# A change to a kernel

A Trainium2 kernel in raw Bass. Each change is traced through the code before it is run; then its result is given, and at the end why.

## The inputs

From the reference program:

~~~python
D_MODEL = 1024
BATCH = 1
SEQ = 512
DEPTH = 2
GRID_W = 64
CTX_LEN = 256
HEAD_DIM = 64
N_HEADS = D_MODEL // HEAD_DIM
A_HEADS = 3 * N_HEADS // 8
A_KV = 2
B_HEADS = N_HEADS // 4
C_HEADS = N_HEADS - A_HEADS - B_HEADS
C_KV = 2
MIX_WIDTH = N_HEADS * HEAD_DIM
WINDOW = 128
A_BLOCK = 128
NA_KH = 8
NA_KW = 16
NA_QCOLS = 16
NA_SLAB = NA_QCOLS + NA_KW
C_BLOCK = 128
FFN_HIDDEN = ((8 * D_MODEL + 3 * 256 - 1) // (3 * 256)) * 256
ROPE_THETA = 10000.0
EPS = 1e-6
NEG_INF = -1e30
_IN_WIDTHS = (A_HEADS * HEAD_DIM, A_KV * HEAD_DIM, A_KV * HEAD_DIM,
              B_HEADS * HEAD_DIM, B_HEADS * HEAD_DIM, B_HEADS * HEAD_DIM,
              C_HEADS * HEAD_DIM, C_KV * HEAD_DIM, C_KV * HEAD_DIM)
IN_WIDTH = sum(_IN_WIDTHS)
IN_SPLIT_POINTS = tuple(int(v) for v in np.cumsum(_IN_WIDTHS)[:-1])
kernel_name = 'hymba_style_diffusion_hybrid_block'
_drawn_inputs = setup_inputs
def setup_inputs(seed: int = 0) -> dict:
    key = jax.random.key(seed)
    ks = jax.random.split(key, 17)
    f32 = jnp.float32
    def nrm(k, shape, s):
        return jax.random.normal(k, shape, f32) * s
    return {
        'x': nrm(ks[0], (BATCH, SEQ, D_MODEL), 1.0),
        'c': nrm(ks[1], (BATCH, D_MODEL), 1.0),
        'ctx': nrm(ks[2], (BATCH, CTX_LEN, D_MODEL), 1.0),
        'c_ctx': nrm(ks[3], (D_MODEL,), 1.0),
        'w_mod': nrm(ks[4], (DEPTH, D_MODEL, 6 * D_MODEL), 0.5 * D_MODEL ** -0.5),
        'b_mod': nrm(ks[5], (DEPTH, 6 * D_MODEL), 0.01),
        'norm_attn': 1.0 + nrm(ks[6], (DEPTH, D_MODEL), 0.01),
        'norm_ffn': 1.0 + nrm(ks[7], (DEPTH, D_MODEL), 0.01),
        'w_in': nrm(ks[8], (DEPTH, D_MODEL, IN_WIDTH), D_MODEL ** -0.5),
        'qk_norm': 1.0 + nrm(ks[9], (DEPTH, 6, HEAD_DIM), 0.01),
        'sink': nrm(ks[10], (DEPTH, A_HEADS), 0.5),
        'rpb': nrm(ks[11], (DEPTH, B_HEADS, 2 * NA_KH - 1, 2 * NA_KW - 1), 0.1),
        'w_out': nrm(ks[12], (DEPTH, MIX_WIDTH, D_MODEL), MIX_WIDTH ** -0.5),
        'w_gate': nrm(ks[13], (DEPTH, D_MODEL, FFN_HIDDEN), D_MODEL ** -0.5),
        'w_up': nrm(ks[14], (DEPTH, D_MODEL, FFN_HIDDEN), D_MODEL ** -0.5),
        'w_down': nrm(ks[15], (DEPTH, FFN_HIDDEN, D_MODEL), FFN_HIDDEN ** -0.5),
    }
def setup_inputs(seed=0):
    import zlib
    import numpy as np
    out = dict(_drawn_inputs(seed))
    spreads = {}
    factors = {'b_mod': 4.519, 'norm_attn': 8.0, 'norm_ffn': 8.0, 'qk_norm': 8.0, 'sink': 8.0, 'rpb': 8.0}
    for name, (base, spread) in spreads.items():
        noise = np.random.default_rng([zlib.crc32(name.encode()), seed]).standard_normal(out[name].shape)
        drawn = base * np.exp(spread * noise) if base else spread * noise
        out[name] = __import__('jax').numpy.asarray(drawn.astype(out[name].dtype))
    for name, factor in factors.items():
        out[name] = (out[name] * factor).astype(out[name].dtype)
    return out
~~~

## The kernel

This version passes the check below. Parts that the changes do not touch are left out, as marked.

~~~python
from contextlib import ExitStack
import numpy as np
import concourse.bass as bass
from concourse import mybir
F32 = mybir.dt.float32
I32 = mybir.dt.int32
F32R = mybir.dt.float32r
F16 = mybir.dt.float16
BF16 = mybir.dt.bfloat16
ALU = mybir.AluOpType
ACT = mybir.ActivationFunctionType
AX_X = mybir.AxisListType.X
P = 128
D = 1024
KT = D // P
LAT, CTX = 512, 256
TOK = LAT + CTX
DEPTH = 2
GRID_W, ROWS = 64, 8
HD = 64
FT = 22
CHUNKS = [8, 8, 6]
# ... lines 23 to 29 left out
MOD_FIRST = 2 * KT
N_START = 4
START_TILES = KT // N_START
N_ADD = KT - 2
FFN_GATE = 5 * KT
# ... lines 35 to 42 stand in the diff
    [("v", 0, None, (A0 + 512, A0 + 576)), ("k", 3, 1, (A0 + 384, A0 + 448))]
    + [("q", i, 0, (A0 + 64 * i, A0 + 64 * (i + 3))) for i in range(3)]
    + [("v", 1, None, (C0 + 512, C0 + 576)), ("k", 11, 5, (C0 + 384, C0 + 448))]
    + [("q", 8 + i, 4, (C0 + 64 * i, C0 + 64 * (i + 3))) for i in range(3)]
    + [("vb", i, None, (B0 + 512 + 128 * i, B0 + 576 + 128 * i)) for i in range(2)]
# ... lines 48 to 50 left out
N_QK = sum(w[0] != "v" for w, *_ in QKV)
O_V = [0, 0, 0, 2, 3, 1, 1, 1]
N_ROPE = sum(w in "qk" for w, *_ in QKV)
QK_UNITS = [j for j, (w, *_) in enumerate(QKV) if w[0] != "v"]
N_LOCAL = sum(w in ("kb", "qb") for w, *_ in QKV)
# ... lines 56 to 61 left out
def attention_steps(layer):
    out = []
    def latent(group, q0, kt, v0, o0):
        for i in range(3):
            for half in range(2):
                for qb in range(4):
                    lo, hi = (max(qb - 1, 0), min(qb + 2, 4)) if group == "A" else (0, 4)
                    vs = [v0 + 128 * t + 64 * half for t in [4, 5] + list(range(lo, hi))]
                    out.append(dict(group=group, q=Q_HEAD[q0 + i][half], k=K_HEAD[kt][half], q0=128 * qb, k0=128 * lo,
                                    local=128 * (hi - lo), v=vs, qt=qb, o=(o0 + i) * 128 + 64 * half,
                                    head=i + 3 * half, qb=qb, lo=lo))
    def context(o):
        for t in range(2):
            for half in range(2):
                if o < 3:
                    g, q, k, v0, hd = "A", o, 3, V_AT[0] + 512, o + 3 * half
                elif o < 5:
# ... lines 79 to 81 left out
                out.append(dict(group=g, q=Q_HEAD[q][half], k=K_HEAD[k][half], q0=LAT + 128 * t, k0=0, local=0,
                                v=[v0 + 64 * half, v0 + 128 + 64 * half], qt=4 + t,
                                o=o * 128 + 64 * half, head=hd, qb=None, lo=0))
# ... lines 85 to 115 left out
    before = [p for p in STEPS[:g] if p["layer"] == s["layer"]][-2:]
# ... lines 117 to 119 left out
    return sum(what(s) for s in STEPS[:g])
# ... lines 121 to 148 left out
BANK_AT = {item: i for i, item in enumerate(BANKS)}
def trunk(nc, x, c, ctx, c_ctx, w_mod, b_mod, norm_attn, norm_ffn, w_in, qk_norm, sink, rpb, w_out,
# ... lines 151 to 153 left out
    with ExitStack() as stack:
        at = [(nc.sbuf_base + 63) // 64 * 64]
        def place(name, shape, dt, where=None):
            size = (2 if dt in (F16, BF16) else 4) * int(np.prod(shape[1:]))
            addr = at[0] if where is None else where
            if where is None:
                at[0] += (size + 63) // 64 * 64
            return nc.alloc_sbuf_tensor_at(name, shape, dt, offset=addr)
        def sem(name):
            return stack.enter_context(nc.semaphore(name))
# ... lines 164 to 186 left out
        weight_sum = place("weight_sum", [P, 2 * FT], F32)
        weight_bits = place("weight_bits", [P, 2], F32)
        weight_scale = place("weight_scale", [P, 3, 2 * FT], F32)
        vecs = place("vecs", [P, P + N_ROWS], F32)
        silu_c = place("silu_c", [P, 2 * KT], F32)
# ... lines 192 to 213 left out
        b0 = at[0]
# ... lines 215 to 217 left out
        window32 = place("window32", [P, 2, P], F32, b0 + 45056)
        inv_row = [place(f"inv_row{i}", [12, P], F32, b0 + 46080 + i * 512) for i in range(2)]
        for i, where in enumerate((a0, b0 + 24576, b0 + 47104, b0)):
            mod_start[i] = place(f"mod_start{i}", [P, 8, 4 * P], F32, where)
        c0 = at[0]
        o = place("o", [P, 6, D], F32)
        hidden = place("hidden", [P, 2, 8, TOK], F32R, b0)
        tokens = place("tokens", [P, 6, D], F32, b0)
        raw_q = [place(f"raw_q{i}", [P, TOK], F32, (c0, c0 + 3072, b0 + 40960)[i]) for i in range(3)]
        q_n = [place(f"q_n{i}", [P, LAT], F32, c0 + 6144 + i * 2048) for i in range(2)]
        q_raw = [place(f"q_raw{i}", [P, TOK], F32, c0 + 10240 + i * 3072) for i in range(2)]
        q_sin = place("q_sin", [P, LAT], F32, c0 + 16384)
        q_split = [place(f"q_split{i}", [P, 2, TOK], F16, c0 + 18432 + i * 3072) for i in range(2)]
# ... lines 231 to 238 stand in the diff
        pair_raw = [place(f"pair_raw{i}", [P, 2, 8, P], F32, where)
                    for i, where in enumerate((b0, b0 + 15360, a0 + 40960, c0 + 14336))]
        pair_w = [place(f"pair_w{i}", [P, 2, 2, 8, P], F16, where)
                  for i, where in enumerate((b0 + 30720, b0 + 39936, a0 + 24576, a0 + 32768))]
        zeros = place("zeros", [P, 1, 64], F32, c0)
        rows_v = place("rows_v", [P, P], F32, c0 + 256)
        rows_c = place("rows_c", [N_ROWS, P], F32, c0 + 768)
        rows_s = place("rows_s", [N_ROWS, P], F32, c0 + 1280)
        assert at[0] <= nc.sbuf_usable_end, (at[0], nc.sbuf_usable_end)
        acc = [stack.enter_context(nc.psum_tensor(f"acc{i}", [P, 1024], F32)) for i in range(2)]
        side = stack.enter_context(nc.psum_tensor("side", [P, 1024], F32))
        small = stack.enter_context(nc.psum_tensor("small", [P, 512], F32))
        mod_ps = stack.enter_context(nc.psum_tensor("mod_ps", [P, 512], F32))
# ... lines 252 to 258 left out
        mod_start_in = [sem(f"mod_start_in{i}") for i in range(N_START)]
        ident_in = sem("ident_in")
        ssq_done, mod_row_ready, mod_turned = sem("ssq_done"), sem("mod_row_ready"), sem("mod_turned")
        q_turned, q_row, silu_split = sem("q_turned"), sem("q_row"), sem("silu_split")
        mod_taken = sem("mod_taken")
# ... lines 264 to 270 stand in the diff
        filled, zeros_set = sem("filled"), sem("zeros_set")
        pair_in = [sem(f"pair_in{i}") for i in range(4)]
        weight_sq, weight_ps, scale_bits, weight_scaled = sem("weight_sq"), sem("weight_ps"), sem("scale_bits"), sem("weight_scaled")
        weight_hi, weight_mul, pair_ready = sem("weight_hi"), sem("weight_mul"), sem("pair_ready")
        scale_back = sem("scale_back")
# ... lines 276 to 309 left out
        def u_gate(l, ch):
            return u_out(l) + KT + sum(2 * n + KT for n in CHUNKS[:ch])
        def u_down(l, ch):
            return u_gate(l, ch) + 2 * CHUNKS[ch]
        def u_pair(l, f, s):
            ch = sum(f >= sum(CHUNKS[:c + 1]) for c in range(len(CHUNKS)))
            return u_gate(l, ch) + 2 * (f - sum(CHUNKS[:ch])) + s
        ring = []
        for ll in range(DEPTH):
            ring += [(u_in(ll) + j, 2) for j in range(16)]
            ring += [(u_mod(n), 1) for n in range(len(ATTN_MOD) if ll == 0 else 0)]
            ring += [(u_out(ll) + j, 6) for j in range(KT)]
# ... lines 322 to 344 left out
        def _(sp):
# ... lines 346 to 375 left out
            def load_mod(n):
                ll, m = ATTN_MOD[n]
# ... lines 378 to 391 left out
            def inv_from_dram(l, j):
# ... lines 393 to 401 left out
                for half in range(2):
                    src = bass.AP(inv_dram.tensor, (i % 2) * 2 * TOK + half * w, [[0, 64], [1, w]])
                    sp.dma_start(inv_b[i % 2][64 * half:64 * half + 64, 0:w], src).then_inc(inv_in[i % 2], 16)
            def stack_up(l, j):
                if j not in QK_UNITS:
                    return
                kind, t, _, _ = QKV[j]
# ... lines 409 to 421 left out
            for l in range(DEPTH):
# ... lines 423 to 481 left out
                def load_pair(f):
                    if f < 2:
                        sp.wait_ge(ot_ps, l * KT + 1)
                    elif f < 4:
                        sp.wait_ge(unit_done, u_out(l) + KT)
                    else:
                        sp.wait_ge(pair_ready, 2 * (l * FT + f - 1))
                    for s, w in enumerate((w_gate, w_up)):
                        sp.dma_start(pair_raw[home(f)][:, s, :, :],
                                     w[l, :, f * P:f * P + P].rearrange("(k p) n -> p k n", p=P)).then_inc(pair_in[home(f)], 16)
                def load_down(ch, j):
                    u, n, f0 = u_down(l, ch) + j, CHUNKS[ch], sum(CHUNKS[:ch])
                    sp.wait_ge(split_ready, ring_of[u] - 1)
                    sp.dma_start(raw_w[u % 2][:, 0:n, :],
                                 w_down[l, f0 * P:(f0 + n) * P, P * j:P * j + P].rearrange("(k p) n -> p k n", p=P)
                                 ).then_inc(raw_in[u % 2], 16)
                for j in range(0 if l == 0 else 2, KT):
                    load_out(j)
                    if j in (2, 3):
                        load_pair(j - 2)
                for ch, n in enumerate(CHUNKS):
# ... lines 503 to 515 stand in the diff
            sp.wait_ge(out_in, 64)
        @block.gpsimd
        def _(pool):
            pool.memset(ones[:, :], 1.0).then_inc(filled, 1)
            pool.memset(eps[:, :], EPS).then_inc(filled, 1)
            pool.memset(zeros[:, :, :], 0.0).then_inc(zeros_set, 1)
            def split(u, n):
# ... lines 523 to 526 left out
                pool.tensor_scalar(split_w[slot][:, 0, 0:n, :], raw_w[slot][:, 0:n, :], 1.0, 0.0,
                                   ALU.mult, ALU.add).then_inc(hi_w, 1)
# ... lines 529 to 531 left out
            for l in range(DEPTH):
                def rope_cos(j):
# ... lines 534 to 540 left out
                    pool.tensor_tensor(q_raw[qi % 2][:, 0:LAT], q_n[i % 2][:, :], cos[:, :], ALU.mult).then_inc(q_cos_ready, 1)
# ... lines 542 to 551 left out
                def bias_tables(h, i):
# ... lines 553 to 557 left out
                    if i == 0:
                        pool.tensor_scalar(wide[:, h, :, :], wide[:, h, :, :], score_scale[:, 1, 3 * l + 1:3 * l + 2], 0.0,
                                           ALU.mult, ALU.add).then_inc(bias_x8, 1)
                        return
                    pool.wait_ge(bias_x8, l * 4 + h + 1)
                    pool.tensor_tensor(bias[h][:, i - 1, :].rearrange("p (c r) -> p r c", r=ROWS),
                                       wide[:, h, :, BIAS_AT[i - 1]:BIAS_AT[i - 1] + 32],
                                       columns[:, i - 1:i, :].broadcast_to((P, ROWS, 32)), ALU.add
                                       ).then_inc(bias_ready, 1)
                def minus_top(g):
                    s, i = STEPS[g], g - LAYER_STEPS[l][0]
                    gi = 3 * l + "ABC".index(s["group"])
                    pool.wait_ge(top, g + 1)
                    pool.tensor_scalar(stat[:, 1, i:i + 1], stat[:, 0, i:i + 1], score_scale[:, 2, gi:gi + 1], SHIFT, ALU.mult,
                                       ALU.add).then_inc(neg_top, 1)
                def take_output(k):
                    gk = k + sum(N_GROUPS[:l])
# ... lines 575 to 584 left out
                    if s["local"]:
                        pool.tensor_tensor(o[:, 0:4, s["o"]:s["o"] + HD], o_sum[gk % 2][:, :, :], r, ALU.mult).then_inc(o_ready, 1)
                    else:
                        pool.tensor_tensor(o[:, 4:6, s["o"]:s["o"] + 2 * HD].rearrange("p t (h d) -> p t h d", h=2),
                                           o_sum[gk % 2][:, :, :].rearrange("p (t h) d -> p t h d", h=2),
                                           r.rearrange("p (t h) d -> p t h d", h=2), ALU.mult).then_inc(o_ready, 1)
# ... lines 591 to 607 left out
                def split_pair(f, s):
                    n = 2 * (l * FT + f) + s
                    raw, w = pair_raw[home(f)][:, s, :, :], pair_w[home(f)]
                    pool.wait_ge(weight_hi, n + 1)
                    pool.tensor_scalar(raw, raw, weight_scale[:, 1, 2 * f + s:2 * f + s + 1], 0.0, ALU.mult, ALU.add
                                       ).then_inc(weight_mul, 1)
                    pool.wait_ge(weight_mul, n + 1)
# ... lines 615 to 622 stand in the diff
                    f0 = sum(CHUNKS[:ch])
                    for f in range(f0 + 2, f0 + n):
                        split_pair(f, 0)
# ... lines 626 to 634 stand in the diff
            pe.wait_ge(ident_in, 16)
            pe.transpose(small[:, 0:P], rows_v[:, :], ident[:, :])
            pe.transpose(small[:, P:P + N_ROWS], rows_c[:, :], ident[0:N_ROWS, 0:N_ROWS]).then_inc(vec_ps, 1)
            pe.wait_ge(x_in, 16)
            pe.wait_ge(ctx_in, 16)
            for k in range(KT):
                if k >= 2:
                    pe.wait_ge(xt_act if k % 2 == 0 else xt_dve, k // 2)
                for t in range(6):
                    mm = pe.transpose(acc[k % 2][:, P * t:P * t + P], tokens[:, t, P * k:P * k + P], ident[:, :])
                mm.then_inc(xt_ps, 1)
            pe.wait_ge(rows_ready, 1)
            pe.transpose(side[:, 0:N_ROWS], rows_s[:, :], ident[0:N_ROWS, 0:N_ROWS]).then_inc(scale_ps, 1)
            def free_bank(item):
# ... lines 649 to 654 left out
                elif c < len(ATTN_MOD):
# ... lines 656 to 658 left out
            def modulation(n):
# ... lines 660 to 670 left out
                for part in range(2):
                    for k in range(KT):
                        mm = pe.matmul(ps[0:4, 0:P], silu4[:, k, :], split_w[u % 2][:, part, k, :],
                                       start=(part == 0 and k == 0), stop=(part == 1 and k == KT - 1))
                mm.then_inc(unit_done, 1)
            def first_modulations(i):
# ... lines 677 to 679 left out
                elif i:
                    pe.wait_ge(mod_rows_ready, i - 1 if i == 2 else i)
                ps = acc[1][0:2, 512:1024] if i == 1 else small[0:2, :]
                for k in range(KT):
                    mm = pe.matmul(ps, silu_c[:, k::KT], mod_start[i][:, k, :],
                                   start=(k == 0), stop=(k == KT - 1))
                mm.then_inc(mod_start_done, 1)
            def turn_first_modulations(i):
# ... lines 688 to 690 left out
                for a in range(2 * START_TILES):
                    mm = pe.transpose(mod_ps[:, 2 * a:2 * a + 2], mod_rows[:, 512 * i + P * a:512 * i + P * a + P], ident[0:2, 0:2])
                mm.then_inc(mod_first, 1)
            def sum_squares(nu, w):
# ... lines 695 to 701 left out
                for t in range(w // P):
                    mm = pe.matmul(side[:, TOK + t:TOK + t + 1], sq[(KT - 1) % 2][:, P * t:P * t + P], ones[:, 0:1],
                                   start=False, stop=(t == w // P - 1))
                mm.then_inc(ssq_done, 1)
            def spread_inverse(nu, w):
                pe.wait_ge(inv_ready, nu + 1)
                for t in range(w // P):
                    mm = pe.matmul(side[:, P * t:P * t + P], norm_inv[:, t:t + 1].broadcast_to((P, P)), ident[:, :],
                                   start=True, stop=True)
                mm.then_inc(inv_spread, 1)
            def dense_tile(slot, weights, k, n, moving, w):
                for part in (0, 1, 2):
                    for a, b in ((0, 512), (512, TOK))[:1 if w == LAT else 2]:
                        mm = pe.matmul(acc[slot][:, a:b], weights[:, part == 2, k, :],
                                       moving[:, part == 1, k, a:b],
                                       start=(k == 0 and part == 0), stop=(k == n - 1 and part == 2))
                if k == n - 1:
                    mm.then_inc(unit_done, 1)
# ... lines 720 to 739 left out
            for l in range(DEPTH):
# ... lines 741 to 759 left out
                def after_copy(j):
                    if not 0 <= j < 16:
                        return
                    kind, t, _, _ = QKV[j]
# ... lines 764 to 766 left out
                    if kind[0] == "v":
                        pe.wait_ge(qkv_copied, l * 16 + j + 1)
                        src = raw_q[j % 3]
                        if kind == "v":
                            for i in range(6):
                                mm = pe.transpose(side[:, P * i:P * i + P], src[:, P * i:P * i + P], ident[:, :])
                        else:
# ... lines 774 to 777 left out
                            for i in range(2):
                                mm = pe.transpose(mod_ps[:, 256 + P * i:256 + P * i + P], src[:, LAT + P * i:LAT + P * i + P], ident[:, :])
                        mm.then_inc(v_ps, 1)
                    else:
# ... lines 782 to 785 left out
                        tiles = 6 if kind[0] == "k" else width(l) // P
# ... lines 787 to 790 left out
                        for t in range(tiles):
                            c = t
                            mm = pe.matmul(mod_ps[:, c:c + tiles + 1:tiles], sq[slot][:, P * t:P * t + P],
                                           pair_ones[:, 0:P:64], start=True, stop=True)
                        mm.then_inc(q_ssq, 1)
# ... lines 796 to 802 left out
                def after_norm(j):
# ... lines 804 to 809 left out
                    pe.matmul(small[:, 0:LAT], swap[:, :], q_n[i % 2][:, :], start=True, stop=True).then_inc(q_swapped, 1)
# ... lines 811 to 831 left out
                def score(g):
# ... lines 833 to 850 left out
                    at_ = s["base"]
# ... lines 852 to 854 left out
                    while done < s["local"]:
                        size = min(256 - at_ % 256, s["local"] - done)
                        pieces.append((at_, s["k0"] + done, size, done // P))
                        at_, done = at_ + size, done + size
                    for at_, k0, size, first in pieces:
# ... lines 860 to 862 left out
                        mm = pe.matmul(out_, q, ks[:, s["k"], 1, k0:k0 + size], start=False, stop=not masks)
                        for b, which in masks:
                            a = at_ + P * (b - first)
                            mm = pe.matmul(acc[g % 2][:, a:a + P], ident16[:, :], window[:, which, :],
                                           start=False, stop=b == masks[-1][0])
                    mm.then_inc(scores, 1)
                def turn(g):
# ... lines 870 to 872 left out
                    for c, (a, b) in enumerate(s["chunks"], c0_):
# ... lines 874 to 876 left out
                        for t in range(a, b, P):
                            mm = pe.transpose(turned_at[BANK_AT["p", c] % 3][:, t - a:t - a + P], prob[g % 3][:, 1 + t:1 + t + P], ident[:, :])
                        mm.then_inc(prob_ps, 1)
                def weigh(g):
# ... lines 881 to 886 left out
                    if i % 4 == 0 and i:
                        pe.wait_ge(o_summed, sum(N_GROUPS[:l]) + i // 4)
                    at_ = 128 * (i % 4)
                    for t, vc in enumerate(s["v"]):
                        pe.matmul(small[:, at_:at_ + 128], prob_t[g % 4][:, 0, P * t:P * t + P], v[:, 2 * vc:2 * vc + 128],
                                  start=(t == 0), stop=False)
                        mm = pe.matmul(small[:, at_:at_ + HD], prob_t[g % 4][:, 1, P * t:P * t + P], v[:, 2 * vc:2 * vc + HD],
                                       start=False, stop=(t == len(s["v"]) - 1))
                    mm.then_inc(o_ps, 1)
# ... lines 896 to 911 left out
                pe.wait_ge(o_ready, sum(N_GROUPS[:l + 1]))
                def outputs_to_features(m):
                    if m >= 2:
                        pe.wait_ge(ot_lo, l * KT + m - 1)
                    for t in range(n_t):
                        mm = pe.transpose((side, acc[1])[m % 2][:, P * t:P * t + P], o[:, t, P * m:P * m + P], ident[:, :])
                    mm.then_inc(ot_ps, 1)
# ... lines 919 to 936 left out
                sum_squares(2 * l + 1, width(l))
                spread_inverse(2 * l + 1, width(l))
                for ch, n in enumerate(CHUNKS):
                    f0 = sum(CHUNKS[:ch])
                    pe.wait_ge(resid, 32 * l + KT * (ch + 1) - 1)
# ... lines 942 to 951 stand in the diff
                        n = l * FT + f
                        for s, drained in ((0, silu_done), (1, prod_done)):
                            pe.wait_ge(pair_ready, 2 * n + s + 1)
                            if n:
                                pe.wait_ge(drained, n)
                            if s == 1:
                                pe.wait_ge(resid, 32 * l + KT * (ch + 1))
# ... lines 959 to 961 left out
                    for f in range(f0, f0 + n):
                        if f == 0:
                            pe.wait_ge(pair_ready, 2 * (l * FT + 1))
                            if l:
                                pe.wait_ge(silu_done, l * FT)
                                pe.wait_ge(prod_done, l * FT)
                            pe.wait_ge(resid, 32 * l + KT)
                            dense_pair([pair_w[home(0)][:, s, :, :, :] for s in range(2)], act16, width(l), act_tile)
                        else:
# ... lines 971 to 978 stand in the diff
                            pe.wait_ge(hid_lo, l * FT + f0 + (n - 1 if k == 0 else n))
                    for j in range(KT):
                        u = u_down(l, ch) + j
# ... lines 982 to 987 stand in the diff
                    pe.wait_ge(y_act if t % 2 == 0 else y_dve, t // 2)
                for k in range(KT):
                    mm = pe.transpose(acc[t % 2][:, P * k:P * k + P], x_t[:, k, P * t:P * t + P], ident[:, :])
                mm.then_inc(y_ps, 1)
        @block.scalar
        def _(sc):
# ... lines 994 to 996 left out
            for half in range(2):
                sc.dma_start(rows_c[2 * KT:N_ROWS, 64 * half:64 * half + 64], qk_norm.rearrange("l g d -> (l g) d")
# ... lines 999 to 1005 left out
            sc.activation(silu_c[:, :], vecs[:, P:P + 2 * KT], ACT.Silu).then_inc(silu_c_ready, 1)
# ... lines 1007 to 1009 left out
            def squares(nu, w, ready, between=None):
                for k in range(KT):
# ... lines 1012 to 1014 left out
                    if k == 0:
                        if nu % 2:
                            sc.wait_ge(q_normed, N_QK * (nu // 2 + 1))
                        elif nu:
                            sc.wait_ge(scaled_ready, nu * KT)
                    elif k >= 3:
                        sc.wait_ge(ssq_part, nu * N_ADD + k - 2)
                    elif nu % 2:
                        sc.wait_ge(q_ssq, N_QK * (nu // 2 + 1))
                    elif nu:
# ... lines 1025 to 1043 left out
            for l in range(DEPTH):
# ... lines 1045 to 1093 left out
                for j in range(16):
                    take_root(j - 1)
                    if j < 16:
                        kind, t, _, _ = QKV[j]
# ... lines 1098 to 1135 left out
                def take_modulation(n):
# ... lines 1137 to 1139 left out
                    if n:
                        ll, m = ATTN_MOD[n - 1]
# ... lines 1142 to 1180 left out
                def square_pair(f):
                    loads = sum(home(p) == home(f) for p in range(f + 1)) + l * sum(home(p) == home(f) for p in range(FT))
                    for s in range(2):
                        sc.wait_ge(pair_in[home(f)], 32 * loads)
                        if l or f or s:
                            sc.wait_ge(weight_sq, 2 * (l * FT + f) + s)
                        sc.activation(squares_out[:, :], pair_raw[home(f)][:, s, :, :].rearrange("p k n -> p (k n)"), ACT.Square,
                                      accum_out=weight_sum[:, 2 * f + s:2 * f + s + 1]).then_inc(weight_sq, 1)
                def round_pair(f):
                    sc.wait_ge(weight_scaled, l * FT + f + 1)
                    if f >= 4:
                        sc.wait_ge(unit_done, u_pair(l, f - 2, 1) + 1)
                    elif f >= 2:
# ... lines 1194 to 1197 left out
                def first_pairs(k):
                    if k in (1, 2):
                        square_pair(k - 1)
                    if k in (4, 5):
                        round_pair(k - 4)
# ... lines 1203 to 1223 stand in the diff
                            round_pair(f + 2)
            for t in range(0, 4, 2):
                sc.wait_ge(y_ps, t + 1)
                sc.activation(tokens[:, t, :], acc[0][:, :], ACT.Copy).then_inc(y_act, 1)
        @block.vector
        def _(ve):
# ... lines 1230 to 1232 left out
            ve.tensor_copy(vecs[:, :], small[:, 0:P + N_ROWS]).then_inc(vec_ready, 1)
# ... lines 1234 to 1237 left out
            ve.tensor_scalar(row_max[0:N_ROWS, 1:2], row_max[0:N_ROWS, 0:1], 2.0 ** -11, 2.0 ** -30, ALU.mult, ALU.max).then_inc(scale_step, 1)
# ... lines 1239 to 1242 left out
            ve.tensor_scalar(rows_s[:, :], ones[0:N_ROWS, :], row_max[0:N_ROWS, 2:3], None, ALU.mult).then_inc(rows_ready, 1)
# ... lines 1244 to 1248 left out
            def modulations(i):
                two = dict(s=2, a=2)
# ... lines 1251 to 1253 left out
                ve.tensor_tensor(mod[:, 0, 0:MOD_FIRST, :].rearrange("p (s k) a -> p s k a", s=2)[:, :, k0:k1, :], ps, b,
                                 ALU.add).then_inc(mod_ready, 1)
                ve.wait_ge(mod_ready, i + 1)
                g = vecs[:, 48 + k0:48 + k1].rearrange("p (m a) -> p m a", a=1).broadcast_to((P, START_TILES, 2))
                ve.scalar_tensor_tensor(out=gain[:, 0, 0, k0:k1, :], in0=mod[:, 0, KT + k0:KT + k1, :], scalar=1.0, in1=g,
                                        op0=ALU.add, op1=ALU.mult).then_inc(gain_ready, 1)
                ve.wait_ge(gain_ready, i + 1)
            def gains(l, which):
                m0, n = KT * (1 + 3 * which), 1 if (l, which) == (1, 1) else 2
                g = vecs[:, 64 * l + 48 + KT * which:64 * l + 56 + KT * which].rearrange("p (m a) -> p m a", a=1).broadcast_to((P, KT, n))
                ve.scalar_tensor_tensor(out=gain[:, l, which, :, 0:n], in0=mod[:, l, m0:m0 + KT, 0:n], scalar=1.0, in1=g,
                                        op0=ALU.add, op1=ALU.mult).then_inc(gain_ready, 1)
            ve.wait_ge(vec_ready, 1)
            ve.wait_ge(silu_c_ready, 1)
            by_k = silu_c[:, :].rearrange("p (b k) -> p k b", b=2)
# ... lines 1269 to 1271 left out
            ve.tensor_tensor(fold[:, :], ident[0:4, 0:2], ident[0:4, 2:4], ALU.add).then_inc(silu_split, 1)
            def add_square(nu, k, w):
# ... lines 1274 to 1276 left out
                ve.tensor_tensor(inv[:, 0:w], inv[:, 0:w], sq[k % 2][:, 0:w], ALU.add).then_inc(ssq_part, 1)
            for k in range(1, KT - 1):
                add_square(0, k, TOK)
            def finish_scales():
# ... lines 1281 to 1286 left out
                ve.scalar_tensor_tensor(out=isig, in0=pairs[:, :, 0:1], scalar=1.0 / SCALE, in1=pairs[:, :, 1:2],
                                        op0=ALU.mult, op1=ALU.mult).then_inc(scale_ready, 1)
# ... lines 1289 to 1291 left out
                ve.tensor_scalar(score_scale[:, 2, :], score_scale[:, 0, :], -1.0, None, ALU.mult).then_inc(scale_ready, 1)
                for l in range(DEPTH):
                    ve.tensor_scalar(sinks[:, 6 * l:6 * l + 6], sinks[:, 6 * l:6 * l + 6], score_scale[:, 1, 3 * l:3 * l + 1], None,
                                     ALU.mult).then_inc(sinks_ready, 1)
                g = vecs[:, P + 2 * KT:P + N_ROWS]
                ve.tensor_tensor(g, g, q_scale[:, 2 * KT:N_ROWS], ALU.mult).then_inc(scale_ready, 1)
# ... lines 1298 to 1339 left out
            for l in range(DEPTH):
                w = width(l)
                normed(2 * l, l, TOK)
                def take_values(j):
                    if not 0 <= j < 16:
                        return
                    kind, t, grp, _ = QKV[j]
                    slot = (u_in(l) + j) % 2
                    if kind[0] == "v":
# ... lines 1349 to 1354 left out
                        for b_, e_, ps in pieces:
                            mm = ve.tensor_copy(out_[:, b_:e_, 0, :], ps[:, 0:(e_ - b_) * HD].rearrange("p (b d) -> p b d", d=HD))
                        mm.then_inc(v_hi, 1)
                        ve.wait_ge(v_hi, l * 4 + i + 1)
                        for b_, e_, ps in pieces:
                            mm = ve.tensor_tensor(out_[:, b_:e_, 1, :], ps[:, 0:(e_ - b_) * HD].rearrange("p (b d) -> p b d", d=HD),
                                                  out_[:, b_:e_, 0, :], ALU.subtract)
                        mm.then_inc(v_ready, 1)
# ... lines 1363 to 1371 left out
                def norm_tile(j):
                    if not 0 <= j < 16 or QKV[j][0][0] == "v":
                        return
                    kind, t, grp, _ = QKV[j]
# ... lines 1376 to 1388 left out
                    if kind in "qk":
# ... lines 1390 to 1392 left out
                        ve.scalar_tensor_tensor(out=q_n[r % 2][:, :], in0=raw[:, 0:LAT], scalar=g, in1=inv_[:, 0:LAT],
                                                op0=ALU.mult, op1=ALU.mult).then_inc(q_normed, 1)
                    else:
                        rc = dict(r=ROWS)
                        ve.wait_ge(q_ready, l * N_ROPE + rope_before(j))
                        ve.scalar_tensor_tensor(out=staged[:, 0:LAT].rearrange("p (c r) -> p c r", **rc),
                                                in0=raw[:, 0:LAT].rearrange("p (r c) -> p c r", **rc), scalar=g,
                                                in1=inv_[:, 0:LAT].rearrange("p (r c) -> p c r", **rc),
                                                op0=ALU.mult, op1=ALU.mult).then_inc(q_normed, 1)
                        ve.wait_ge(q_normed, i + 1)
                        ve.sem_inc(t_ready, 1)
                def largest(j):
# ... lines 1405 to 1413 left out
                    ve.tensor_scalar(v_scale[:, i, 1:2], v_max[:, i, 0:1], 2.0 ** -14, 2.0 ** -60, ALU.mult, ALU.max).then_inc(v_step, 1)
# ... lines 1415 to 1424 left out
                def rotate(j):
                    if not 0 <= j < 16 or QKV[j][0] not in "qk":
                        return
                    kind, t, _, _ = QKV[j]
# ... lines 1429 to 1432 left out
                    ve.tensor_tensor(q_sin[:, :], small[:, 0:LAT], sin[:, :], ALU.mult).then_inc(q_sin_ready, 1)
# ... lines 1434 to 1436 left out
                    ve.tensor_tensor(q_raw[i % 2][:, 0:LAT], q_raw[i % 2][:, 0:LAT], q_sin[:, :], ALU.add).then_inc(q_ready, 1)
                    ve.wait_ge(q_ready, r + 1)
                    ve.sem_inc(t_ready, 1)
# ... lines 1440 to 1449 left out
                def top_of(g):
# ... lines 1451 to 1456 left out
                    if s["bias"]:
                        var = VARIANT[s["qb"]]
                        ve.wait_ge(bias_ready, 12 * l + 3 * s["head"] + 3)
                        part = acc[g % 2][:, CTX:CTX + 256]
                        ve.tensor_tensor(part, part, bias[s["head"]][:, var, :], ALU.add).then_inc(biased, 1)
# ... lines 1462 to 1464 left out
                def minus_top(g):
# ... lines 1466 to 1468 left out
                    ve.tensor_scalar(stat[:, 1, i:i + 1], stat[:, 0, i:i + 1], score_scale[:, 2, gi:gi + 1], SHIFT, ALU.mult,
                                     ALU.add).then_inc(neg_top, 1)
# ... lines 1471 to 1476 left out
                def sum_outputs(k):
# ... lines 1478 to 1484 left out
                    ve.tensor_reduce(o_sum[gk % 2][:, :, :], small[:, :].rearrange("p (s h d) -> p s d h", s=4, h=2), AX_X,
                                     ALU.add).then_inc(o_summed, 1)
# ... lines 1487 to 1514 left out
                ve.tensor_reduce(act_scale[:, l, 0:1], act_bound[:, 0:2 * nb * KT], AX_X, ALU.add).then_inc(bound_step, 1)
                def scale_activations():
# ... lines 1517 to 1521 left out
                    ve.tensor_scalar(back, act_bound[:, 0:1], 2.0 ** 50, 2.0 ** -63, ALU.mult, ALU.max).then_inc(act_scaled, 1)
# ... lines 1523 to 1525 left out
                    ve.tensor_scalar(ffn_gain, ffn_gain, scale, None, ALU.mult).then_inc(act_scaled, 1)
                    ve.tensor_scalar(ffn_shift, ffn_shift, scale, None, ALU.mult).then_inc(act_scaled, 1)
                def scale_weights(f):
# ... lines 1529 to 1533 left out
                    ve.tensor_scalar(weight_scale[:, 0, cols], weight_bits[:, :], 2.0 ** 50, 2.0 ** -63, ALU.mult, ALU.max
                                     ).then_inc(scale_back, 1)
                    ve.wait_ge(scale_back, n + 1)
                    ve.tensor_scalar(weight_scale[:, 2, cols], weight_scale[:, 0, cols], act_scale[:, l, 1:2], None, ALU.mult)
                    ve.reciprocal(weight_scale[:, 1, cols], weight_scale[:, 0, cols]).then_inc(weight_scaled, 1)
                for m in range(KT):
                    vs = v_scale[:, 4 * l + O_V[m], 1:2]
                    ve.wait_ge(ot_hi, l * KT + m + 1)
                    if m in (3, 4):
                        i = ve.scalar_tensor_tensor(out=act[:, 1, m, 0:LAT].rearrange("p (r c) -> p c r", r=ROWS),
                                                    in0=(side, acc[1])[m % 2][:, 0:LAT].rearrange("p (c r) -> p c r", r=ROWS), scalar=vs,
                                                    in1=act[:, 0, m, 0:LAT].rearrange("p (r c) -> p c r", r=ROWS).bitcast(F32),
                                                    op0=ALU.mult, op1=ALU.subtract)
                        if w == TOK:
                            i = ve.scalar_tensor_tensor(out=act[:, 1, m, LAT:TOK], in0=(side, acc[1])[m % 2][:, LAT:TOK], scalar=vs,
                                                        in1=act[:, 0, m, LAT:TOK].bitcast(F32), op0=ALU.mult, op1=ALU.subtract)
                    else:
                        i = ve.scalar_tensor_tensor(out=act[:, 1, m, 0:w], in0=(side, acc[1])[m % 2][:, 0:w], scalar=vs,
                                                    in1=act[:, 0, m, 0:w].bitcast(F32), op0=ALU.mult, op1=ALU.subtract)
# ... lines 1553 to 1564 left out
                for ch, n in enumerate(CHUNKS):
                    f0 = sum(CHUNKS[:ch])
                    def product(f):
                        n = l * FT + f
# ... lines 1569 to 1572 left out
                        ve.scalar_tensor_tensor(out=prod[:, 0:w], in0=acc[1][:, 0:w], scalar=weight_scale[:, 2, 2 * f + 1:2 * f + 2],
                                                in1=silu_g[:, 0:w], op0=ALU.mult, op1=ALU.mult).then_inc(prod_done, 1)
                        if f + 2 < FT:
                            scale_weights(f + 2)
                        ve.wait_ge(hid_hi, n + 1)
                        ve.tensor_tensor(hidden[:, 1, f - f0, 0:w], prod[:, 0:w],
                                         hidden[:, 0, f - f0, 0:w].bitcast(F32), ALU.subtract).then_inc(hid_lo, 1)
                    def add_late(i):
                        ll, m, tiles, streams = LATE[i]
                        ve.wait_ge(mod_sum, i + 1)
                        ve.tensor_tensor(mod[:, ll, m:m + tiles, 0:streams], small[:, 0:4].rearrange("p (a b) -> p a b", b=streams),
                                         vecs[:, 64 * ll + m:64 * ll + m + tiles].rearrange("p (m a) -> p m a", a=1
# ... lines 1585 to 1623 stand in the diff
                        residual(j % 2, x_t[:, j, :], l, mod[:, l, 5 * KT + j, :], w)
            for t in range(1, 4, 2):
                ve.wait_ge(y_ps, t + 1)
                ve.tensor_copy(tokens[:, t, :], acc[1][:, :]).then_inc(y_dve, 1)
N_ROWS = 2 * KT + DEPTH * 6
# ... lines 1629 to 1652 left out
_INS = ['x', 'c', 'ctx', 'c_ctx', 'w_mod', 'b_mod', 'norm_attn', 'norm_ffn', 'w_in', 'qk_norm', 'sink', 'rpb',
# ... lines 1654 to 1668 left out
~~~

## The check

Each version is built for the chip and then run in the instruction-level simulator with its race detector on. The run must end, and the outputs must be finite and agree with the reference within bounds. A version can fail by a data race, a semaphore race, a deadlock, NaN or inf, wrong values, a read of memory that it has not written, or a refusal by the build. The simulator fills memory that was never written with NaN and refuses most reads of bytes that still belong to an earlier tile. The race detector takes semaphore waits and drains, with what follows from them, as order. Queue order serves between TensorE's matmuls and transposes, except in the row-tile case below; on another engine it does not order a compute instruction's write after an earlier compute instruction's read, whatever the distance. It also counts as data races, when nothing orders them, two engines on one PSUM bank and 32-partition quadrant, reads included; two matmuls from different row tiles of one tiling mode into one bank and quadrant; and two Pool instructions in which different Q7 cores both read or both write the same 16 partitions, the cores being counted from each operand's start partition. A wait on an engine's compute instruction covers its earlier compute instructions. Most reads of SBUF or PSUM bytes last written under another tensor's name are refused, padding included.

## Change 1, to the kernel above

~~~diff
--- before.py
+++ after.py
@@ -35,8 +35,10 @@
 ATTN_MOD = [(0, m) for m in range(MOD_FIRST, FFN_GATE)]
 LATE = ([(0, m, 2, 2) for m in range(FFN_GATE, N_MOD, 2)] + [(1, m, 2, 2) for m in range(0, MOD_FIRST, 2)]
         + [(1, m, 4, 1) for m in range(MOD_FIRST, N_MOD, 4)])
+LATE_HALVES = [(i, h) for i, late in enumerate(LATE) for h in range(late[2] // 2)]
 N_LATE_GATE = KT // 2
-LATE_STEPS = [KT * streams for *_, streams in LATE]
+LATE_AT = [f for f in range(FT) if f not in (6, 14)]
+LATE_STEPS = [KT * 2] * len(LATE)
 UNITS_PER_LAYER = 16 + KT + sum(2 * n + KT for n in CHUNKS)
 A0, B0, C0 = 0, 640, 1408
 QKV = (
@@ -231,8 +233,8 @@
         scaled = [place(f"scaled{i}", [P, TOK], F32, c0 + 16384 + i * 3072) for i in range(2)]
         scaled_ffn = [place(f"scaled_ffn{i}", [P, TOK], F32, c0 + 8192 + i * 3072) for i in range(2)]
         mod_rows = place("mod_rows", [2, MOD_FIRST * P], F32, c0 + 2048)
-        mod_chunk = place("mod_chunk", [P, 8, 4 * P], F32, b0 + 49152)
-        mod_acc = place("mod_acc", [P, 4 * P], F32, c0 + 6144)
+        mod_chunk = [place(f"mod_chunk{i}", [P, 8, 2 * P], F32, b0 + 49152 + i * 8192) for i in range(2)]
+        mod_acc = [place(f"mod_acc{i}", [P, 4 * P], F32, c0 + 6144 + i * 2048) for i in range(2)]
         silu_g = place("silu_g", [P, TOK], F32, c0)
         prod = place("prod", [P, TOK], F32, c0 + 3072)
         squares_out = place("squares_out", [P, 8 * P], BF16, c0 + 22528)
@@ -264,7 +266,8 @@
         inv_out = [sem(f"inv_out{i}") for i in range(2)]
         inv_in = [sem(f"inv_in{i}") for i in range(2)]
         mod_start_done, mod_rows_ready, mod_first = sem("mod_start_done"), sem("mod_rows_ready"), sem("mod_first")
-        mod_chunk_in, mod_step, mod_sum, mod_late = sem("mod_chunk_in"), sem("mod_step"), sem("mod_sum"), sem("mod_late")
+        mod_chunk_in = [sem(f"mod_chunk_in{i}") for i in range(2)]
+        mod_half, mod_step, mod_sum, mod_late = sem("mod_half"), sem("mod_step"), sem("mod_sum"), sem("mod_late")
         vecs_in = sem("vecs_in")
         wide_in = sem("wide_in")
         out_in = sem("out_in")
@@ -503,13 +506,10 @@
                     f0 = sum(CHUNKS[:ch])
                     for f in range(f0 + 2, f0 + n):
                         load_pair(f)
-                    load_down(ch, 0)
-                    load_down(ch, 1)
-                    if f0 + n < FT:
-                        load_pair(f0 + n)
-                        load_pair(f0 + n + 1)
-                    for j in range(2, KT):
+                    for j in range(KT):
                         load_down(ch, j)
+                        if j < 2 and f0 + n < FT:
+                            load_pair(f0 + n + j)
             for t in range(4):
                 sp.wait_ge(y_act if t % 2 == 0 else y_dve, t // 2 + 1)
                 sp.dma_start(out[0, P * t:P * t + P, :], tokens[:, t, :]).then_inc(out_in, 16)
@@ -615,8 +615,8 @@
                     pool.tensor_tensor(w[:, s, 1, :, :], raw, w[:, s, 0, :, :], ALU.subtract).then_inc(pair_ready, 1)
                 for j in range(0 if l == 0 else 2, KT):
                     split(u_out(l) + j, 8)
-                    if j in (4, 5):
-                        split_pair(0, j - 4)
+                split_pair(0, 0)
+                split_pair(0, 1)
                 split_pair(1, 0)
                 split_pair(1, 1)
                 for ch, n in enumerate(CHUNKS):
@@ -626,9 +626,13 @@
                         split_pair(f, 1)
                     for j in range(KT):
                         split(u_down(l, ch) + j, n)
-                        if j in (1, 3) and f0 + n < FT:
-                            split_pair(f0 + n + j // 2, 0)
-                            split_pair(f0 + n + j // 2, 1)
+                        if f0 + n == FT:
+                            continue
+                        if j == 0:
+                            split_pair(f0 + n, 0)
+                            split_pair(f0 + n, 1)
+                        if j in (1, 2):
+                            split_pair(f0 + n + 1, j - 1)
         @block.tensor
         def _(pe):
             pe.wait_ge(vecs_in, N_VECS * 16)
@@ -942,10 +946,12 @@
                     def late_modulation(i):
                         pe.wait_ge(mod_step, sum(LATE_STEPS[:i + 1]))
                         _, _, tiles, streams = LATE[i]
+                        if i:
+                            pe.wait_ge(mod_late, i)
                         for a in range(tiles):
                             for b in range(streams):
                                 at_ = (b * tiles + a) * P
-                                mm = pe.matmul(small[:, streams * a + b:streams * a + b + 1], mod_acc[:, at_:at_ + P],
+                                mm = pe.matmul(small[:, streams * a + b:streams * a + b + 1], mod_acc[i % 2][:, at_:at_ + P],
                                                ones[:, 0:1], start=True, stop=True)
                         mm.then_inc(mod_sum, 1)
                     def gate_up(f):
@@ -971,8 +977,8 @@
                             gate_up(f)
                         if f + 2 < FT:
                             sum_weights(l, f + 2)
-                        if l == 0 and 0 <= f - 1 < len(LATE):
-                            late_modulation(f - 1)
+                        if l == 0 and f - 2 in LATE_AT:
+                            late_modulation(LATE_AT.index(f - 2))
                     pe.wait_ge(silu_done, l * FT + f0 + n)
                     def hidden_tile(k):
                         if k in (0, n - 1):
@@ -982,6 +988,8 @@
                         pe.wait_ge(split_ready, ring_of[u] + 1)
                         pe.wait_ge(resid, 32 * l + KT * (ch + 1) + j - 1)
                         dense(u % 2, split_w[u % 2], n, hidden, width(l), hidden_tile)
+                        if l == 0 and ch == len(CHUNKS) - 1 and j in (1, 3):
+                            late_modulation(len(LATE) - 2 + j // 2)
             for t in range(4):
                 pe.wait_ge(resid, 32 * DEPTH)
                 if t >= 2:
@@ -1203,21 +1211,28 @@
                 squares(2 * l + 1, w, lambda k: sc.wait_ge(resid, 32 * l + k + 1), first_pairs)
                 take_norm_root(2 * l + 1, w)
                 shifted(2 * l + 1, l, w)
+                def late_chunk(i, part):
+                    for h, (which, half) in enumerate(LATE_HALVES):
+                        if which != i or half != part:
+                            continue
+                        ll, m = LATE[i][0], LATE[i][1] + 2 * half
+                        if h >= 2:
+                            sc.wait_ge(mod_half, h - 1)
+                        sc.dma_start(mod_chunk[h % 2][:, :, :],
+                                     w_mod[ll, :, P * m:P * (m + 2)].rearrange("(k p) n -> p k n", p=P)
+                                     ).then_inc(mod_chunk_in[h % 2], 16)
                 for ch, n in enumerate(CHUNKS):
                     f0 = sum(CHUNKS[:ch])
                     for f in range(f0, f0 + n):
                         if f + 2 < FT:
                             square_pair(f + 2)
+                        if l == 0 and f in LATE_AT:
+                            late_chunk(LATE_AT.index(f), 0)
                         sc.wait_ge(unit_done, u_pair(l, f, 0) + 1)
                         sc.activation(silu_g[:, 0:w], acc[0][:, 0:w], ACT.Silu, scale=weight_scale[:, 2, 2 * f:2 * f + 1]
                                       ).then_inc(silu_done, 1)
-                        if l == 0 and f < len(LATE):
-                            ll, m, tiles, _ = LATE[f]
-                            if f:
-                                sc.wait_ge(mod_step, sum(LATE_STEPS[:f]))
-                            sc.dma_start(mod_chunk[:, :, 0:tiles * P],
-                                         w_mod[ll, :, P * m:P * (m + tiles)].rearrange("(k p) n -> p k n", p=P)
-                                         ).then_inc(mod_chunk_in, 16)
+                        if l == 0 and f in LATE_AT:
+                            late_chunk(LATE_AT.index(f), 1)
                         sc.wait_ge(prod_done, l * FT + f + 1)
                         sc.activation(hidden[:, 0, f - f0, 0:w], prod[:, 0:w], ACT.Copy).then_inc(hid_hi, 1)
                         if f + 2 < FT:
@@ -1585,39 +1600,48 @@
                                                                                             ).broadcast_to((P, tiles, streams)),
                                          ALU.add).then_inc(mod_late, 1)
                     def late_modulation(i):
-                        _, _, tiles, streams = LATE[i]
-                        ve.wait_ge(mod_chunk_in, 16 * (i + 1))
-                        for k in range(KT):
-                            for b in range(streams):
-                                if k:
-                                    ve.wait_ge(mod_step, sum(LATE_STEPS[:i]) + streams * (k - 1) + b + 1)
-                                elif i:
-                                    ve.wait_ge(mod_step, sum(LATE_STEPS[:i]))
-                                kw = dict(out=mod_acc[:, b * tiles * P:(b + 1) * tiles * P], in0=mod_chunk[:, k, 0:tiles * P],
-                                          scalar=silu_c[:, b * KT + k:b * KT + k + 1])
-                                if k == 0:
-                                    s = ve.tensor_scalar(kw["out"], kw["in0"], kw["scalar"], None, ALU.mult)
-                                else:
-                                    s = ve.scalar_tensor_tensor(**kw, in1=kw["out"], op0=ALU.mult, op1=ALU.add)
-                                s.then_inc(mod_step, 1)
+                        streams = LATE[i][3]
+                        if i >= 2:
+                            ve.wait_ge(mod_sum, i - 1)
+                        for h, (which, half) in enumerate(LATE_HALVES):
+                            if which != i:
+                                continue
+                            ve.wait_ge(mod_chunk_in[h % 2], 16 * (h // 2 + 1))
+                            for k in range(KT):
+                                for b in range(streams):
+                                    step = sum(LATE_STEPS[:i]) + KT * half + streams * k + b
+                                    if k:
+                                        ve.wait_ge(mod_step, step - streams + 1)
+                                    at_ = (b + half) * 2 * P
+                                    kw = dict(out=mod_acc[i % 2][:, at_:at_ + 2 * P], in0=mod_chunk[h % 2][:, k, :],
+                                              scalar=silu_c[:, b * KT + k:b * KT + k + 1])
+                                    if k == 0:
+                                        s = ve.tensor_scalar(kw["out"], kw["in0"], kw["scalar"], None, ALU.mult)
+                                    else:
+                                        s = ve.scalar_tensor_tensor(**kw, in1=kw["out"], op0=ALU.mult, op1=ALU.add)
+                                    s.then_inc(mod_step, 1)
+                            ve.wait_ge(mod_step, step + 1)
+                            ve.sem_inc(mod_half, 1)
                     for f in range(f0, f0 + n):
                         product(f)
-                        if l == 0 and 1 <= f <= len(LATE):
-                            add_late(f - 1)
-                        if l == 0 and f < len(LATE):
-                            late_modulation(f)
+                        if l == 0 and f - 2 in LATE_AT:
+                            add_late(LATE_AT.index(f - 2))
+                        if l == 0 and f in LATE_AT:
+                            late_modulation(LATE_AT.index(f))
                     if l == 0 and ch == 0:
                         ve.wait_ge(mod_late, N_LATE_GATE)
-                    if l == 0 and ch == len(CHUNKS) - 1:
-                        ve.wait_ge(mod_late, len(LATE))
-                        gains(1, 0)
-                        gains(1, 1)
                     if ch == len(CHUNKS) - 1 and l < DEPTH - 1:
                         for j in range(KT):
                             ve.wait_ge(unit_done, u_down(l, ch) + j + 1)
                             residual(j % 2, x_t[:, j, :], l, mod[:, l, 5 * KT + j, :], w)
                             if 1 <= j < KT - 1:
                                 add_square(2 * l + 2, j, w)
+                            if j in (2, 4):
+                                add_late(len(LATE) - 3 + j // 2)
+                            if j == 4:
+                                ve.wait_ge(mod_late, len(LATE))
+                                gains(1, 0)
+                                gains(1, 1)
                         continue
                     for j in range(KT):
                         ve.wait_ge(unit_done, u_down(l, ch) + j + 1)
~~~

### Trace

1. Hunks, in diff order.
- Constants: `LATE_HALVES`, `LATE_AT`, and `LATE_STEPS` now 16 per entry.
- SBUF: `mod_chunk` becomes two tiles of [P, 8, 256] at b0+49152 and b0+57344. `mod_acc` becomes two tiles at c0+6144 and c0+8192.
- Semaphores: `mod_chunk_in` per slot, new `mod_half`.
- SP: down loads and the next chunk's pair loads are interleaved.
- Pool: `split_pair(0, …)` comes after all out splits. Next-chunk pairs come after down units 0, 1, 2.
- PE: new `mod_late` wait, `mod_acc[i % 2]`, late work two f later, and the last two at down j = 1, 3.
- Scalar: `late_chunk` with parts 0 and 1.
- Vector: half-wise accumulation, `add_late` two f later, and the last two adds plus `gains(1, …)` inside the last residual loop of layer 0.

2. Counts. `LATE` has 4 + 8 entries (2 tiles, 2 streams) and 8 entries (4 tiles, 1 stream), so 20 entries, with N_MOD = 48 as six groups of KT. `LATE_AT` is 0..5, 7..13, 15..21, also 20. `LATE_HALVES` has 12 + 16 = 28 entries: h = i for i < 12, then h = 12 + 2(i − 12) + half. Steps per entry are 8·2 in one half, or 8·1 in two halves, both 16. The constant agrees.

3. Step indices. For two streams, `step = 16i + 2k + b`; k = 1, b = 0 gives 16i+2 and the wait is 16i+1, which is the step k = 0, b = 0 that it reads back. The last is 16i+15, so the closing wait is 16i+16. For one stream, half 1, `step = 16i + 8 + k`; k = 1 waits 16i+9, its own k = 0. The last is again 16i+15. Every in-place read follows its write by a wait.

4. Columns. Vector writes at `(b + half) * 2 * P`; PE reads at `(b * tiles + a) * P`. Two streams: b·256 + a·128, equal. One stream: tiles 0, 1 in half 0 and tiles 2, 3 at 256, equal to a·128. The DMA starts at `LATE[i][1] + 2 * half`; the last is m = 46, ending at tile 48, in bounds. All 512 columns of each `mod_acc` are written before the read.

5. Does a `mod_chunk` load overwrite data still being read? `if h >= 2: sc.wait_ge(mod_half, h - 1)` means halves 0..h−2 are consumed, and h−2 is the slot's last user. `mod_half` is raised by `ve.sem_inc` only after `ve.wait_ge(mod_step, step + 1)`, so it does not run ahead of the datapath. Per slot at most one DMA is in flight, so `16 * (h // 2 + 1)` is met only by its own 16 increments. The Trainium skill's DMA page gives exactly that hazard and remedy: one semaphore per in-flight slot. Closed.

6. `mod_acc` reuse: late i waits `mod_sum >= i - 1` for i ≥ 2, so PE has finished late i−2. PE waits `mod_step` of the whole entry. `small`: PE write i needs `mod_late >= i`, so `add_late(i-1)` has read it. For i = 0 the `mod_step` wait covers earlier Vector reads. The PSUM bank sees no unordered pair here.

7. New bytes c0+8192..10240 lie on `scaled_ffn0`. Is it still read? Vector first writes `mod_acc[1]` after `product(1)`, which depends on pair 1's matmuls, which come after all activations were produced from `scaled_ffn`. `pair_raw[3]` begins at c0+14336, `prod` ends at c0+6144. In layer 1, `q_n` on these bytes is written by Vector after its `mod_late` wait for 20, which follows PE's last read. Disjoint or ordered. `mod_chunk` covers the same 16384 bytes as before.

8. The first chunk DMA moves ahead of `unit_done` for pair 0. Scalar has by then passed `squares(2 * l + 1, …)` with `resid` up to 8, so the out projection and, through PE's `o_ready` wait, attention are complete. It has also passed `shifted`. `hidden` ends at b0+49152 and `pair_w[1]` at b0+48128. The left-out placements near b0 cannot be checked further.

9. Scalar against Vector for deadlock. At f = 2 (i = 2, h = 2) `mod_half >= 1` needs late 0, run after `product(0)`; Scalar gave `hid_hi` for f = 0 earlier. Middle, f = 13 (i = 12): part 0 waits 11, part 1 waits 12, meaning late 11, run by Vector at f = 12. f = 15 (i = 13): h = 14 waits 13, half 12, loaded at f = 13. Last, f = 21: h = 26 waits 25 and h = 27 waits 26, both within late 18, run at f = 20. Late 18 needs `mod_sum >= 17`, PE's late 16, at PE f = 20, which does not need Scalar's f = 21. `square_pair(f + 2)` precedes the new wait, so PE's `sum_weights(l, f + 2)` is not held by it.

10. PE against Vector. PE f = 9 runs late 6 (LATE_AT[6] = 7) and needs `mod_late >= 6`; `add_late(5)` ran at f = 7. Nothing runs at f = 8 or 16 on either side. Vector f = 8 runs late 7 and waits `mod_sum >= 6`, PE's late 5 at f = 7. After chunk 0 `mod_late` is 6, above `N_LATE_GATE` = 4. PE f = 21 runs late 17.

11. Tail. PE j = 1 runs late 18: `mod_step` from Vector f = 20, `mod_late >= 18` from `add_late(17)` at f = 21. Vector j = 2 runs `add_late(18)`. PE j = 3 runs late 19, needing `mod_late >= 19` from Vector j = 2, which needs only down unit 2. Vector j = 4 waits down unit 4, issued after late 19, then adds 19 and `gains`. PE j = 4 needs the residual of j = 2, already done. `add_square(2, j)` at j = 1..4 needs Scalar squares that wait on `resid`; one of their other waits (line 1025) is left out. Residuals use layer 0 gates, all in `mod_late` 1..4.

12. Does moving `gains(1, …)` let a reader see old values? It still precedes `normed(2, …)` on Vector, and the ordering semaphore `gain_ready` keeps its sequence: (1,0), then (1,1).

13. SP order at chunk 0: down 0, pair 8 (`pair_ready` 14), down 1, pair 9 (`pair_ready` 16), down 2. Down 0 and down 1 wait only for splits of out units. Pairs 6 and 7 are split before Pool reaches down 0. Scalar's `square_pair(9)` at f = 7 needs pair 9, which waits on nothing from f = 7. No cycle.

14. Pool: `split_pair(8, …)` after down 0 needs `round_pair(8)`, Scalar f = 6. `split_pair(9, 0)` after down 1 needs `round_pair(9)`, Scalar f = 7, which needs PE's pair 7 only. Pair order stays 8.0, 8.1, 9.0, 9.1, so the counts by n hold. At layer start, delaying pair 0 cannot stall the out units, since nothing for them waits on `pair_ready`. In the last chunk `continue` skips pairs that do not exist.

15. One remaining exposure: late 19 now reads `mod_chunk` at Vector f = 21, after `hid_lo` of f = 21. A layer 1 writer of b0+49152 onward ordered only by a `unit_done` from before down unit 2 of layer 0's last chunk would race it. Such writers, if any, are in left-out lines; one ordered by `resid` past the last down residuals or `mod_late` is safe, because Vector runs late 19 before those.

16. No printed line yields a fault. The riskiest new access is the double-buffered chunk reload, closed by `sc.wait_ge(mod_half, h - 1)`. The tail on `small` is closed by `pe.wait_ge(mod_late, i)`. The forecast is a pass, with residual risk of a data race through unseen layer 1 writers.

Verdict before the run: it passes the check (chance of passing: 83 in 100).

### Result

The version passed the check. It also gave the right result on a Trainium2 chip.

## Why change 1 passed

A near version deadlocked:

~~~text
DeadlockException: Deadlock detected!
simulate(): machine quiescent with 15 timeline(s) still parked — deadlock:
  Core 0: DVE waits for ACT, ACT waits for DVE.
  Core 0: DVE is stuck at I-19181 (TensorTensor, kernel.py:1593): hid_hi (Sem219) is 12 and must be >= 13. ACT I-16035 (Activation, kernel.py:1237) would add 1, but comes 1 instruction after I-16033, where ACT is stuck; 31 more instructions would ad
~~~

From that version to this one:

~~~diff
--- before.py
+++ after.py
@@ -1212,7 +1212,7 @@
                 take_norm_root(2 * l + 1, w)
                 shifted(2 * l + 1, l, w)
-                def late_chunk(i):
+                def late_chunk(i, part):
                     for h, (which, half) in enumerate(LATE_HALVES):
-                        if which != i:
+                        if which != i or half != part:
                             continue
                         ll, m = LATE[i][0], LATE[i][1] + 2 * half
@@ -1222,6 +1222,4 @@
                                      w_mod[ll, :, P * m:P * (m + 2)].rearrange("(k p) n -> p k n", p=P)
                                      ).then_inc(mod_chunk_in[h % 2], 16)
-                if l == 0:
-                    late_chunk(0)
                 for ch, n in enumerate(CHUNKS):
                     f0 = sum(CHUNKS[:ch])
@@ -1229,9 +1227,11 @@
                         if f + 2 < FT:
                             square_pair(f + 2)
+                        if l == 0 and f in LATE_AT:
+                            late_chunk(LATE_AT.index(f), 0)
                         sc.wait_ge(unit_done, u_pair(l, f, 0) + 1)
                         sc.activation(silu_g[:, 0:w], acc[0][:, 0:w], ACT.Silu, scale=weight_scale[:, 2, 2 * f:2 * f + 1]
                                       ).then_inc(silu_done, 1)
                         if l == 0 and f in LATE_AT:
-                            late_chunk(LATE_AT.index(f) + 1)
+                            late_chunk(LATE_AT.index(f), 1)
                         sc.wait_ge(prod_done, l * FT + f + 1)
                         sc.activation(hidden[:, 0, f - f0, 0:w], prod[:, 0:w], ACT.Copy).then_inc(hid_hi, 1)
~~~

The place most likely to break was the chunk prefetch on the Scalar queue. `late_chunk` waits for `mod_half`, which Vector raises only after finishing a half, and at each `f` in `LATE_AT` Vector runs `late_modulation` after `product(f)`. `product(f)` itself waits for `hid_hi`, which Scalar raises after the prefetch. Scalar must therefore never wait, before it raises `hid_hi` of an `f`, for a half that Vector consumes in that same `f`.

The near version called `late_chunk(LATE_AT.index(f) + 1)`. At f = 12 the index is 11, so it asked for both halves of late 12, h = 12 and h = 13. `sc.wait_ge(mod_half, h - 1)` with h = 13 needs 12, which late 11 supplies, and Vector runs late 11 at f = 12 after `product(12)`. There `ve.wait_ge(hid_hi, n + 1)` needs 13, the value in the message: `hid_hi` is 12. The Activation that would raise it follows Scalar's stuck instruction, which is likely the h = 13 wait or its DMA.

In this version `late_chunk(LATE_AT.index(f), 1)` asks for h = 13 at f = 13. Its target of 12 is reached by late 11 at f = 12, already released by Scalar's `hid_hi` of f = 12. The last trip, h = 27 at f = 21, needs 26, given by late 18 at f = 20. The rule comes from the code and the message: in-order queues must not wait on each other's later instruction.

The trace in hindsight. The forecast was right. Step 9 decided it: part 1 at f = 13 "waits 12, meaning late 11, run by Vector at f = 12", which is the count that the near version breaks.

Step 10 is false in "Nothing runs at f = 8 or 16 on either side": Vector runs late 7 at f = 8 and late 14 at f = 16; only PE's late work and `add_late` skip those trips.

Step 14 is false in "needs PE's pair 7 only": `round_pair(9)` also waits for `weight_scaled` at 10, which Vector gives in `product(7)`. No cycle follows.

Step 11 is false in "which needs only down unit 2": `add_late(18)` also waits for `mod_sum` at 19, which PE gives in late 18 at j = 1, and it follows `add_square(2, 1)` and `add_square(2, 2)` on Vector. PE's late 18 comes before late 19, so this wait closes no cycle.

Steps 8, 11 and 15 leaned on left-out lines. The pass settles their doubts for the simulator about the `mod_chunk` bytes and the tail squares; the chip run showed a right result.

To carry over. When a prefetch on one queue waits for a consumer on another, run the trip where one item begins to need two buffers, and check that the awaited half is consumed in an earlier trip than the one whose semaphore the prefetching queue has yet to raise.
